# A change to a kernel

A Trainium2 kernel in raw Bass. Each change is traced through the code before it is run; then its result is given, and at the end why.

## The inputs

From the reference program:

~~~python
D_MODEL = 1024
BATCH = 1
SEQ = 256
DEPTH = 2
P_DIM = 256
NORM_EPS = 1e-6
MLA_HEADS = 8
MLA_Q_RANK = 384
MLA_KV_RANK = 256
MLA_NOPE = 64
MLA_ROPE = 32
MLA_V = 64
ROPE_THETA = 10000.0
Q_BLOCK = 128
DIL_CONFIGS = ((128, 1), (512, 4), (2048, 16))
DIL_GROUPS = len(DIL_CONFIGS)
DIL_HEADS_PER_GROUP = 8
DIL_HEADS = DIL_GROUPS * DIL_HEADS_PER_GROUP
DIL_HEAD_DIM = 64
DIL_WIDTH = DIL_HEADS * DIL_HEAD_DIM
D_FF = 3584
N_EXPERTS = 8
TOP_K = 2
D_EXPERT = 3584
N_DENSE_LAYERS = (DEPTH + 1) // 2
N_MOE_LAYERS = DEPTH // 2
IN_WIDTHS = (MLA_Q_RANK, MLA_KV_RANK, MLA_ROPE, DIL_WIDTH, DIL_WIDTH, DIL_WIDTH, D_MODEL, D_MODEL)
D_IN = sum(IN_WIDTHS)
kernel_name = "hybrid_mla_dilated_moe_ple"
_drawn_inputs = setup_inputs
def setup_inputs(seed: int = 0) -> dict:
    key = jax.random.key(seed)
    keys = jax.random.split(key, 32)
    counter = iter(range(32))
    nk = lambda: keys[next(counter)]
    w = lambda shape, fan_in: jax.random.normal(nk(), shape, jnp.float32) * (fan_in ** -0.5)
    gain = lambda shape: 1.0 + 0.05 * jax.random.normal(nk(), shape, jnp.float32)
    start = jax.random.randint(nk(), (BATCH, 1), 0, 1024, dtype=jnp.int32)
    positions = start + jnp.arange(SEQ, dtype=jnp.int32)[None, :]
    return {
        "x": jax.random.normal(nk(), (BATCH, SEQ, D_MODEL), jnp.float32),
        "p": jax.random.normal(nk(), (DEPTH, BATCH, SEQ, P_DIM), jnp.float32),
        "positions": positions,
        "attn_norm": gain((DEPTH, D_MODEL)),
        "w_in": w((DEPTH, D_MODEL, D_IN), D_MODEL),
        "q_norm": gain((DEPTH, MLA_Q_RANK)),
        "w_uq": w((DEPTH, MLA_Q_RANK, MLA_HEADS * (MLA_NOPE + MLA_ROPE)), MLA_Q_RANK),
        "kv_norm": gain((DEPTH, MLA_KV_RANK)),
        "w_ukv": w((DEPTH, MLA_KV_RANK, MLA_HEADS * (MLA_NOPE + MLA_V)), MLA_KV_RANK),
        "w_br_mla": w((DEPTH, MLA_HEADS * MLA_V, D_MODEL), MLA_HEADS * MLA_V),
        "w_br_dil": w((DEPTH, DIL_HEADS_PER_GROUP * DIL_HEAD_DIM, D_MODEL), DIL_HEADS_PER_GROUP * DIL_HEAD_DIM),
        "w_out": w((DEPTH, D_MODEL, D_MODEL), D_MODEL),
        "ffn_norm": gain((DEPTH, D_MODEL)),
        "dense_w_gate": w((N_DENSE_LAYERS, D_MODEL, D_FF), D_MODEL),
        "dense_w_up": w((N_DENSE_LAYERS, D_MODEL, D_FF), D_MODEL),
        "dense_w_down": w((N_DENSE_LAYERS, D_FF, D_MODEL), D_FF),
        "router_w": w((N_MOE_LAYERS, D_MODEL, N_EXPERTS), D_MODEL),
        "router_b": 0.01 * jax.random.normal(nk(), (N_MOE_LAYERS, N_EXPERTS), jnp.float32),
        "moe_w_gate": w((N_MOE_LAYERS, N_EXPERTS, D_MODEL, D_EXPERT), D_MODEL),
        "moe_w_up": w((N_MOE_LAYERS, N_EXPERTS, D_MODEL, D_EXPERT), D_MODEL),
        "moe_w_down": w((N_MOE_LAYERS, N_EXPERTS, D_EXPERT, D_MODEL), D_EXPERT),
        "ple_norm": gain((DEPTH, D_MODEL)),
        "ple_w_gate": w((DEPTH, D_MODEL, D_MODEL), D_MODEL),
        "ple_w_proj": w((DEPTH, P_DIM, D_MODEL), P_DIM),
        "final_norm": gain((D_MODEL,)),
    }
def setup_inputs(seed=0):
    import zlib
    import numpy as np
    out = dict(_drawn_inputs(seed))
    spreads = {}
    factors = {'q_norm': 4.904, 'kv_norm': 3.171, 'router_b': 22.25, 'ple_norm': 3.361}
    for name, (base, spread) in spreads.items():
        noise = np.random.default_rng([zlib.crc32(name.encode()), seed]).standard_normal(out[name].shape)
        drawn = base * np.exp(spread * noise) if base else spread * noise
        out[name] = __import__('jax').numpy.asarray(drawn.astype(out[name].dtype))
    for name, factor in factors.items():
        out[name] = (out[name] * factor).astype(out[name].dtype)
    return out
~~~

## The kernel

This version passes the check below. Parts that the changes do not touch are left out, as marked.

~~~python
from contextlib import ExitStack
import numpy as np
import concourse.bass as bass
from concourse import mybir
F32 = mybir.dt.float32
F32R = mybir.dt.float32r
I32 = mybir.dt.int32
U32 = mybir.dt.uint32
ALU = mybir.AluOpType
ACT = mybir.ActivationFunctionType
AX = mybir.AxisListType
P = 128
D = 1024
S = 256
T = S // P
KD = D // P
CH = 512
EPS = 1e-6
QR, KVR, ROPE, NOPE, VD, MH = 384, 256, 32, 64, 64, 8
HQK = NOPE + ROPE
LAT = QR + KVR
# ... lines 22 to 28 left out
BIG = 1e30
SLAB, UNIT = 2048, 1024
RAW, RING = 6, 4
# ... lines 32 to 38 stand in the diff
PLG0 = [FF0[0] + UPE + 2, FF0[1] + UPE * NE]
S_MOE = FF0[1] // 2
N_SLABS = PLG0[1] // 2 + 4
EV_OPS = [2] * 7 + [4, 4] + [2] * 10
# ... lines 43 to 57 stand in the diff
        return [(2.0 ** (-8.0 / m)) ** (i + 1) for i in range(m)]
# ... lines 59 to 66 stand in the diff
    ctx = ExitStack()
    with ctx:
        ctx.enter_context(nc.allow_non_contiguous_dma(reason="small transposing loads of positions"))
# ... lines 70 to 72 left out
        top = [base]
        def at(name, shape, dtype, offset):
            return nc.alloc_sbuf_tensor_at(name, shape, dtype=dtype, offset=offset)
        def sb(name, shape, dtype=F32):
            n = int(np.prod(shape[1:])) * 4
            t = at(name, shape, dtype, top[0])
            top[0] += (n + 31) // 32 * 32
            return t
        def region(n):
            top[0] = (top[0] + 127) // 128 * 128
            r = top[0]
            top[0] += n
# ... lines 85 to 87 left out
        lo = sb("lo", [P, RING, UNIT], F32R)
        xs = sb("xs", [P, T, D])
        hT_hi = sb("hT_hi", [P, KD, S], F32R)
# ... lines 91 to 96 stand in the diff
        iota = sb("iota", [P, P])
        cmask = sb("cmask", [P, 256])
        dist = sb("dist", [P, DG, 256])
# ... lines 100 to 117 left out
        Dr = region(36864)
        Mr = region(20480)
        Tr = region(20480)
        assert top[0] <= nc.sbuf_usable_end, (top[0], nc.sbuf_usable_end)
        qT = at("qT", [P, 12, S], F32, Dr)
        kT = at("kT", [P, 12, S], F32, Dr + 12288)
        vd = at("vd", [P, T, DW], F32, Dr + 24576)
        qT_lo = at("qT_lo", [P, 12, S], F32R, Dr)
# ... lines 126 to 135 stand in the diff
        vm = at("vm", [P, T, MH, VD], F32, Mr + 16384)
        gates = at("gates", [P, 2, T, D], F32, Mr)
        hnat = at("hnat", [P, T, D], F32, Tr)
        junk = at("junk", [P, 4, CH], F32, Tr + 8192)
        lat = at("lat", [P, T, LAT + ROPE], F32, Tr)
        latT_hi = at("latT_hi", [P, KQ + KKV, S], F32R, Tr + 5376)
        latT_lo = at("latT_lo", [P, KQ + KKV, S], F32R, Tr + 10496)
# ... lines 143 to 146 left out
        qk_hi = [at(f"qk_hi{j}", [P, 2, DG, S], F32R, o) for j, o in enumerate((Tr, qk_odd))]
        dint = at("dint", [P, 256], I32, Mr)
        dand = at("dand", [P, 256], I32, Mr + 1024)
# ... lines 150 to 198 left out
        ps = ctx.enter_context(nc.psum_tensor("ps", [P, 8, CH], F32))
# ... lines 200 to 209 left out
        v_link, g_link = sem("v_link"), sem("g_link")
# ... lines 211 to 220 left out
        class Layer:
            def __init__(self, name, index):
# ... lines 223 to 236 left out
                self.ptev = sem(name + "ptev")
                self.pv = sem(name + "pv")
                self.oev = sem(name + "oev")
                self.otr = sem(name + "otr")
                self.ohi = sem(name + "ohi")
                self.olo = sem(name + "olo")
# ... lines 243 to 258 left out
        (r_w, r_log, r_v, r_sg, r_msk, r_rank, r_np, hn_h, hn_l) = (sem("r_" + n) for n in (
            "w", "log", "v", "sg", "msk", "rank", "np", "hnh", "hnl"))
# ... lines 261 to 263 left out
             "scat", "xadd", "hn"))
        out_done, fin_act, fin_vec = sem("out_done"), sem("fin_act"), sem("fin_vec")
        def tok_blocks(dst, n):
# ... lines 267 to 276 stand in the diff
            return 4 + 2 * (r % 2) if r < 6 else 4
        def pe_blocks(i):
            return ps[:, 4 + 2 * i, :].rearrange("p (t k j) -> p t k j", t=T, j=P)
        groups = [(h, t) for h in range(2) for t in range(T)]
        def pair_of(src, hp):
            return src[:].rearrange("p (m b) s -> p b m s", b=DH // 2)[:, hp]
        def hT_groups(dst):
            return ([dst[:, 4 * h:4 * h + 4, P * t:P * t + P] for h, t in groups],
                    [ps[:, 4 + j, :].rearrange("p (k q) -> p k q", q=P) for j in range(4)])
        def lat_groups(dst):
            ds, banks = [], []
            for t in range(T):
                for k0, n, bank in ((0, KQ, 4 + 2 * t), (KQ, KKV, 5 + 2 * t)):
                    ds.append(dst[:, k0:k0 + n, P * t:P * t + P])
# ... lines 291 to 307 left out
        def _(sp):
# ... lines 309 to 316 left out
            def load(s, src, ds=0):
                sp.wait_ge(lo_done, 2 * s + 2 + ds)
                sp.dma_start(raw[:, s % RAW, :], src).then_inc(raw_in[s % RAW], 16)
# ... lines 320 to 346 left out
        def _(g):
# ... lines 348 to 370 left out
            def load_gain(src):
                g.dma_start(gain[:], src.partition_broadcast(P)).then_inc(gain_in, 16)
# ... lines 373 to 456 left out
        def _(a):
            cur = [0]
            def split_to(n, dyn=0, de=0, kinds=None):
                while cur[0] < n:
                    u = cur[0]
                    s = u // 2
                    if u == 0:
                        a.wait_ge(raw0_in, 16)
                    else:
                        a.wait_ge(raw_in[s % RAW], 16 * (s // RAW + 1) + de)
                    a.wait_ge(used, dyn + u + 1)
                    src, dst = unit_views(u, raw, hi)
                    a.activation(dst, src, ACT.Copy).then_inc(hi_done, 1)
                    cur[0] += 1
            def square_lat(n):
                for j, (src, spare) in enumerate(lat_pairs()):
                    a.activation(spare, src, ACT.Square, accum_out=ss[:, j:j + 1]).then_inc(n.sq, 1)
# ... lines 474 to 482 left out
            def round_groups(trs, his, dsts, banks, base=0):
                for j, (dst, bank) in enumerate(zip(dsts, banks)):
                    a.wait_ge(trs, base + j + 1)
                    a.activation(dst, bank, ACT.Copy).then_inc(his, 1)
            def hT_round(n, h):
                dsts, banks = hT_groups(hT_hi)
                for j in (2 * h, 2 * h + 1):
                    a.wait_ge(n.tr, n.g + j + 1)
                    a.activation(dsts[j], banks[j], ACT.Copy).then_inc(n.hi, 1)
# ... lines 492 to 495 left out
            def done(u, dyn=0):
                a.wait_ge(used, dyn + u + 1 + US0)
            def attn(i, dyn=0, de=0):
                y, b = layers[i], LBASE[i]
                kw = dict(dyn=dyn, de=de)
# ... lines 501 to 515 left out
                for t in range(T):
                    a.activation(lat[:, t, 0:CH], ps[:, 2 + t, :], ACT.Copy, scale=col(y.n1, t)).then_inc(y.ev_act, 1)
# ... lines 518 to 532 left out
                for c in range(2):
# ... lines 534 to 536 left out
                    for t in range(T):
                        a.activation(qnat[:, t, 4 * c:4 * c + 4, :],
                                     ps[:, 2 * ((5 + c) % 2) + t, 0:384].rearrange("p (h d) -> p h d", d=HQK),
                                     ACT.Copy).then_inc(y.ev_act, 1)
                for c in range(2):
# ... lines 542 to 544 left out
                    for t in range(T):
                        v = ps[:, 2 * ((7 + c) % 2) + t, :].rearrange("p (h d) -> p h d", d=NOPE + VD)
                        a.activation(knat[:, t, 4 * c:4 * c + 4, 0:NOPE], v[:, :, 0:NOPE], ACT.Copy).then_inc(y.ev_act, 1)
                        a.activation(vm[:, t, 4 * c:4 * c + 4, :], v[:, :, NOPE:NOPE + VD], ACT.Copy).then_inc(y.ev_act, 1)
                a.wait_ge(y.rope_k, 1)
                def chunk_evac(j):
                    done(b + U_Q + 4 * j + 3)
                    if j >= 2:
                        a.wait_ge(y.tround, CHUNK_ROUND[j - 2] + 1)
                    bank = 2 * ((9 + j) % 2) if j < 3 else 0
# ... lines 555 to 557 left out
                def exps(n):
                    a.wait_ge(y.smax, n + 1)
                    if n >= 4:
                        a.wait_ge(y.oev, n - 3)
                    nh, w = (MLA_BATCHES[n][2], 128 * (MLA_BATCHES[n][0] + 1)) if n < NB_M else (
                        1, 3 * 128 * (DIL_BATCHES[n - NB_M][0] + 1))
# ... lines 564 to 568 left out
                def pt_evac(n):
# ... lines 570 to 572 left out
                    nb = 4 if n < NB_M else 3 * (DIL_BATCHES[n - NB_M][0] + 1)
                    bank = 7 if n < NB_M else 4
                    if nb > 4:
                        a.activation(pT[:, n % 2, 4:nb, :], ps[:, 5, 0:P * (nb - 4)].rearrange("p (b q) -> p b q", q=P), ACT.Copy)
# ... lines 577 to 582 stand in the diff
                def gate_evac(j, func, sig):
                    done(b + U_G + 4 * j + 3)
                    for t in range(T):
                        a.activation(gates[:, j // 2, t, CH * (j % 2):CH * (j % 2) + CH], ps[:, GATE_BANKS[t], :], func,
                                     scale=col(y.n1, t)).then_inc(sig, 1)
                for j in range(3):
                    split_to(b + U_Q + 4 * j + 7, **kw)
                    chunk_evac(j)
                for j in range(3, 6):
                    u, n = b + U_Q + 4 * j, 2 * (j - 3)
                    split_to(u + 6, **kw)
# ... lines 594 to 596 left out
                    split_to(u + 7, **kw)
                    chunk_evac(j)
                    split_to(u + 8, **kw)
                    exps(n + 1)
                    pt_evac(n)
                split_to(b + U_G + 5, **kw)
# ... lines 603 to 605 left out
                split_to(b + U_G + 7, **kw)
                for n in range(NB_M, NB + 1):
                    x = FILL_AT.get(n, 0)
                    if n < NB:
                        exps(n)
                    if x % 4 == 3 and x < 16:
# ... lines 612 to 635 stand in the diff
                if i == 1:
                    split_to(b + U_O + 7, **kw)
                    ple_turn_hi(1)
                split_to(b + U_O + 8, **kw)
                square(y.n2, 0)
                if i == 0:
                    split_to(b + U_FF + 2)
                hT_round(y.n2, 0)
                split_to(b + U_FF + (3 if i == 0 else 2), **kw)
                square(y.n2, 1)
                hT_round(y.n2, 1)
            def ple_turn_hi(i):
                y = layers[i]
                a.wait_ge(y.ptr2, 1)
                a.activation(tok_blocks(peT_hi, 2), pe_blocks(i), ACT.Copy).then_inc(y.phi, 1)
# ... lines 651 to 657 left out
            def proj_out(c):
                done(PROJ0[1] + c)
                for t in range(T):
                    a.activation(pp[c][:, t, :], ps[:, PROJ_BANKS[c][t], :], ACT.Copy).then_inc(layers[1].pout, 1)
# ... lines 662 to 665 left out
                a.activation(f_sig[:, 0, :], ps[:, 0, :], ACT.Sigmoid, scale=col(layers[0].n2, 0))
                a.activation(f_sig[:, 1, :], ps[:, 1, :], ACT.Sigmoid, scale=col(layers[0].n2, 1)).then_inc(f_sigd, 1)
            def f_round(n):
# ... lines 669 to 678 stand in the diff
                cur[0] = ub
                split_to(ub + 5, dj, dr)
                f_round(j + 1)
# ... lines 682 to 685 left out
            cur[0] = b + 80
# ... lines 687 to 711 left out
            for t in range(T):
                a.activation(hn_hi[:, t, :], hnat[:, t, :], ACT.Copy, scale=col(n2, t)).then_inc(hn_h, 1)
# ... lines 714 to 721 left out
            with a.Fori(0, npv) as q:
                dq = q * (UPE * NE)
                rq = q * (16 * 7 * NE)
                def gather_round(ex):
                    a.wait_ge(e_gath, ex + 1)
                    a.activation(hs_hi[:], ps[:, 6:8, :].rearrange("p b (k s) -> p (b k) s", s=P),
                                 ACT.Copy).then_inc(e_hsh, 1)
                def step(ub, dyn, dr, ch, ex, first=False, sel_t=False, ysc=(), gath=None):
# ... lines 730 to 735 left out
                    a.activation(eaT_hi[:], ps[:, 6, :].rearrange("p (k s) -> p k s", s=P), ACT.Copy).then_inc(e_hi, 1)
# ... lines 737 to 741 left out
                    if sel_t:
                        a.wait_ge(e_st, ex + 1)
                        a.activation(selT[:], ps[:, 7, 0:S], ACT.Copy)
                        a.activation(gslot[:], ps[:, 7, S:S + 1], ACT.Copy).then_inc(e_stev, 1)
# ... lines 746 to 750 left out
                def y_round(c, u, dyn, ex):
                    done(u, dyn)
                    a.wait_ge(e_stev, ex + 1)
                    a.activation(y_hi[:, CH * c:CH * c + CH], ps[:, 4 + c, :], ACT.Copy, scale=gslot[:, 0:1]).then_inc(e_yhi, 1)
# ... lines 755 to 780 left out
                a.activation(eaT_hi[:], ps[:, 6, :].rearrange("p (k s) -> p k s", s=P), ACT.Copy).then_inc(e_hi, 1)
# ... lines 782 to 786 left out
            kw = dict(dyn=dyn, de=de)
# ... lines 788 to 800 left out
            for t in range(T):
                m = hnat[:, t, 0:CH]
                a.activation(m, m, ACT.Copy, scale=col(nfin, t)).then_inc(fin_act, 1)
        @block.vector
        def _(v):
            cur = [0]
# ... lines 807 to 811 left out
            def split_to(n, dyn=0):
                while cur[0] < n:
                    u = cur[0]
                    v.wait_ge(hi_done, dyn + u + 1)
                    src, h = unit_views(u, raw, hi)
                    _, dst = unit_views(u, raw, lo)
                    v.tensor_tensor(dst, src, h, ALU.subtract).then_inc(lo_done, 1)
                    cur[0] += 1
            def done(u, dyn=0):
                v.wait_ge(used, dyn + u + 1 + US0)
# ... lines 822 to 847 left out
            def rest_groups(his, los, hi_d, lo_d, banks, base=0):
                for j, (h, l, bank) in enumerate(zip(hi_d, lo_d, banks)):
                    v.wait_ge(his, base + j + 1)
                    v.tensor_tensor(l, bank, h, ALU.subtract).then_inc(los, 1)
            def hT_rest(n, h):
                his, (los, banks) = hT_groups(hT_hi)[0], hT_groups(hT_lo)
                for j in (2 * h, 2 * h + 1):
                    v.wait_ge(n.hi, n.g + j + 1)
                    v.tensor_tensor(los[j], banks[j], his[j], ALU.subtract).then_inc(n.lo, 1)
# ... lines 857 to 893 left out
            def attn(i, dyn=0):
# ... lines 895 to 921 left out
                def round_rest(r, dst, rr):
                    v.wait_ge(y.tround, r + 1)
                    b0 = round_banks(r)
                    if dst == "qk":
                        d = qT[:, 4 * rr:4 * rr + 4, :] if rr < 3 else kT[:, 4 * (rr - 3):4 * (rr - 3) + 4, :]
                        v.tensor_copy(d.rearrange("p k (t j) -> p t k j", t=T), pair_blocks(b0)).then_inc(y.tevac, 1)
                    else:
                        d = (qmT if dst == "mq" else kmT)[0:HQK, 4 * rr:4 * rr + 4, :]
                        v.tensor_copy(d.rearrange("p k (t j) -> p t k j", t=T), pair_blocks(b0, HQK)).then_inc(y.tevac, 1)
# ... lines 931 to 954 left out
                def normalise(n):
                    v.wait_ge(y.pv, n + 1)
                    o = ps[:, 6, :]
                    if n < NB_M:
                        t, h0, nh = MLA_BATCHES[n]
                        dst = o_mla[:, t, h0 * 64:(h0 + nh) * 64]
                    else:
                        (t, h0), nh = DIL_BATCHES[n - NB_M], 1
                        dst = o_dil[:, t, h0 * 64:(h0 + nh) * 64]
                    link(v.reciprocal(rsum[:, n % 4, 0:nh], sums[:, n % 4, 0:nh]))
                    v.tensor_tensor(dst.rearrange("p (h d) -> p h d", d=64),
                                    o[:, 0:64 * nh].rearrange("p (h d) -> p h d", d=64),
                                    rsum[:, n % 4, 0:nh].unsqueeze(2).to_broadcast([P, nh, 64]),
                                    ALU.mult).then_inc(y.oev, 1)
                def rest_pair(hp):
                    for m, (src, dst) in enumerate(((qT, qT_lo), (kT, kT_lo))):
# ... lines 971 to 980 stand in the diff
                    for dst, rr in ROUNDS_AFTER[j]:
                        round_rest(r, dst, rr)
                        r += 1
                for j in range(3, 6):
# ... lines 985 to 990 left out
                    round_rest(j + 3, "qk", j - 1)
# ... lines 992 to 996 left out
                round_rest(9, "qk", 5)
                split_to(b + U_G + 5, dyn)
                normalise(5)
                rest_pair(0)
                split_to(b + U_G + 7, dyn)
                for n in range(NB_M, NB + 2):
                    if n < NB:
# ... lines 1004 to 1020 stand in the diff
                        dst = merged[:, t, CH * c:CH * c + CH] if n < 2 else gv
                        v.tensor_tensor(dst, gv, ps[:, BRANCH_BANKS[n][t], :], ALU.mult).then_inc(y.ev_vec, 1)
# ... lines 1023 to 1027 left out
                def merged_rest(h):
                    his, (los, banks) = hT_groups(hT_hi)[0], hT_groups(hT_lo)
                    for j in (2 * h, 2 * h + 1):
# ... lines 1031 to 1047 stand in the diff
                gain_ready(y.n2)
                add_and_gain(i, y.n2, 0, 0)
                if i == 1:
                    v.wait_ge(rw_in, 32)
                    link(v.tensor_copy(rw_hl[:, :, 0, :], rw[:]))
                    v.tensor_tensor(rw_hl[:, :, 1, :], rw[:], rw_hl[:, :, 0, :], ALU.subtract).then_inc(r_w, 1)
                    split_to(b + U_O + 7, dyn)
                    ple_turn_lo(1)
                split_to(b + U_O + 8, dyn)
                if i == 0:
                    split_to(b + U_FF + 2)
                hT_rest(y.n2, 0)
                split_to(b + U_FF + (3 if i == 0 else 2), dyn)
                done(b + U_O + 7)
# ... lines 1062 to 1067 left out
            def ple_turn_lo(i):
                y = layers[i]
                v.wait_ge(y.phi, 1)
                v.tensor_tensor(tok_blocks(peT_lo, 2), pe_blocks(i), tok_blocks(peT_hi, 2), ALU.subtract).then_inc(y.plo, 1)
# ... lines 1072 to 1092 left out
            def f_rest():
                v.tensor_tensor(tok_blocks(faT_lo, 4), pair_blocks(6), tok_blocks(faT_hi, 4), ALU.subtract).then_inc(f_lo, 1)
            def f_add(c, bank=4):
                for t in range(T):
                    m = xs[:, t, CH * c:CH * c + CH]
# ... lines 1098 to 1113 stand in the diff
                    f_add(1)
                split_to(ub + 5, dj)
                v.wait_ge(f_hi, n)
# ... lines 1117 to 1121 left out
                done(ub + 5, dj)
                f_add(0)
                split_to(ub + 12, dj)
                done(ub + 9, dj)
# ... lines 1126 to 1165 left out
            v.scalar_tensor_tensor(out=hn_lo[:, 0, :], in0=hnat[:, 0, :], scalar=col(n2, 0), in1=hn_hi[:, 0, :],
                                   op0=ALU.mult, op1=ALU.subtract).then_inc(hn_l, 1)
# ... lines 1168 to 1179 left out
            v.tensor_tensor(dv[:], mx8[:, :, 0], mx8[:, :, 1], ALU.subtract).then_inc(r_v, 1)
# ... lines 1181 to 1202 left out
            v.scalar_tensor_tensor(out=hn_lo[:, 1, :], in0=hnat[:, 1, :], scalar=col(n2, 1), in1=hn_hi[:, 1, :],
                                   op0=ALU.mult, op1=ALU.subtract).then_inc(hn_l, 1)
# ... lines 1205 to 1207 left out
            with v.Fori(0, npv) as q:
# ... lines 1209 to 1213 left out
                def y_rest(c, ex):
                    v.wait_ge(e_yhi, ex * 2 + (c + 1))
                    v.scalar_tensor_tensor(out=y_lo[:, CH * c:CH * c + CH], in0=ps[:, 4 + c, :], scalar=gslot[:, 0:1],
                                           in1=y_hi[:, CH * c:CH * c + CH], op0=ALU.mult, op1=ALU.subtract).then_inc(e_ylo, 1)
# ... lines 1218 to 1229 left out
                def step(ub, dyn, ch, ex, ysc=(), scat=False, sel_next=None, gath=None):
# ... lines 1231 to 1236 left out
                    v.tensor_tensor(eaT_lo[:], ps[:, 6, :].rearrange("p (k s) -> p k s", s=P), eaT_hi[:],
                                    ALU.subtract).then_inc(e_lo, 1)
# ... lines 1239 to 1276 left out
                v.tensor_tensor(eaT_lo[:], ps[:, 6, :].rearrange("p (k s) -> p k s", s=P), eaT_hi[:],
                                ALU.subtract).then_inc(e_lo, 1)
# ... lines 1279 to 1314 left out
            v.wait_ge(nfin.rs, nfin.k + 1)
            for t in range(T):
                m = hnat[:, t, CH:D]
# ... lines 1318 to 1324 stand in the diff
                wl = lo[:, u % RING, 0:nk * w].rearrange("p (k n) -> p k n", k=nk)
# ... lines 1326 to 1338 stand in the diff
                for h in range(units):
                    if ready and h % 2 == 0:
# ... lines 1341 to 1343 left out
                    unit(u + h, dyn, l_hi, l_lo, (nku, w), nku * h, outs, 0, h == 0, h == units - 1)
            def turn_tiles(src, trs, ready, base, which=(0, 1, 2, 3)):
                for j in which:
                    h, t = groups[j]
                    pe.wait_ge(ready, base + j + 1)
                    for k in range(4):
                        ins = pe.transpose(ps[:, 4 + j, P * k:P * k + P], src[:, t, CH * h + P * k:CH * h + P * k + P], ident[:])
# ... lines 1351 to 1353 left out
            def attn(i, dyn=0):
# ... lines 1355 to 1370 left out
                def evacuated(n):
                    pe.wait_ge(y.ev_act, EV_ACT[n])
# ... lines 1373 to 1395 left out
                def turn_round(r, dst, rr):
                    if r >= 2:
                        pe.wait_ge(y.tevac, r if r > 6 else r - 1)
                    if dst == "qk":
                        evacuated(9 + rr)
                        src = [[chunk[:, rr % 2, t, P * k:P * k + P] for k in range(4)] for t in range(T)]
                    elif dst == "mq":
                        pe.wait_ge(y.rope_q, 1)
                        src = [[qnat[:, t, 4 * rr + k, :] for k in range(4)] for t in range(T)]
                    else:
                        evacuated(8)
                        pe.wait_ge(y.rope_k, 1)
                        src = [[knat[:, t, 4 * rr + k, :] for k in range(4)] for t in range(T)]
# ... lines 1409 to 1413 left out
                def scores(n):
                    if n >= 2:
                        pe.wait_ge(y.smax, n - 1)
                    if n == NB_M:
                        pe.wait_ge(y.ptev, NB_M)
# ... lines 1419 to 1425 left out
                    else:
                        t, h = DIL_BATCHES[n - NB_M]
# ... lines 1428 to 1437 left out
                    ins.then_inc(y.score, 1)
                def turn_probs(n):
                    pe.wait_ge(y.prob, n + 1)
                    if n >= 1:
                        pe.wait_ge(y.ptev, n)
                    nb = 4 if n < NB_M else 3 * (DIL_BATCHES[n - NB_M][0] + 1)
                    bank = 7 if n < NB_M else 4
                    for k in range(nb):
                        ins = pe.transpose(ps[:, bank + k // 4, P * (k % 4):P * (k % 4) + P], pr[:, n % 2, P * k:P * k + P], ident[:])
                    ins.then_inc(y.ptr, 1)
                def values(n):
                    pe.wait_ge(y.ptev, n + 1)
                    if n >= 1:
                        pe.wait_ge(y.oev, n)
                    if n < NB_M:
                        t, h0, nh = MLA_BATCHES[n]
                        for h in range(nh):
                            for k in range(t + 1):
                                ins = pe.matmul(ps[:, 6, 64 * h:64 * h + 64], pT[:, n % 2, (t + 1) * h + k, :],
                                                vm[:, k, h0 + h, :], start=(k == 0), stop=(k == t))
                    else:
                        t, h = DIL_BATCHES[n - NB_M]
                        for m in range(DG):
                            for k in range(t + 1):
                                hd = 64 * (m * DH + h)
                                ins = pe.matmul(ps[:, 6, 0:64], pT[:, n % 2, (t + 1) * m + k, :],
                                                vd[:, k, hd:hd + 64], start=(m == 0 and k == 0),
                                                stop=(m == DG - 1 and k == t))
                    ins.then_inc(y.pv, 1)
                def fill_unit(x):
                    if x < 16:
                        if x % 4 == 0 and x:
# ... lines 1470 to 1483 stand in the diff
                    n = 9 + j
                    evacuated(n - 2)
                    cols(b + U_Q + 4 * j, dyn, hT_hi, hT_lo, (2 * (n % 2), 2 * (n % 2) + 1))
                    for dst, rr in ROUNDS_AFTER[j]:
                        turn_round(r, dst, rr)
                        r += 1
                for j in range(3, 6):
                    evacuated((10, 12, 13)[j - 3])
                    for h in range(4):
                        unit(b + U_Q + 4 * j + h, dyn, hT_hi, hT_lo, (2, CH), 2 * h, (0, 1), 0, h == 0, h == 3)
                        if h == 2:
                            turn_round(j + 3, "qk", j - 1)
                        if h % 2 == 1:
# ... lines 1497 to 1501 left out
                            if n >= 1:
                                turn_probs(n - 1)
                            if n >= 2:
                                values(n - 2)
                pe.wait_ge(y.smax, NB_M)
                fill_unit(0)
                turn_probs(5)
                values(4)
                turn_round(9, "qk", 5)
                fill_unit(1)
                values(5)
                fill_unit(2)
# ... lines 1514 to 1549 stand in the diff
                    if h == 1:
                        turn_tiles(merged, y.mtr, y.madd, 0, (2, 3))
                    if h == 2:
                        pe.wait_ge(y.mlo, 4)
                    unit(b + U_O + h, dyn, hT_hi, hT_lo, (2, CH), 2 * h, (0, 1), 0, h == 0, h == 3)
                pe.wait_ge(y.ev_vec, 8)
                for h in range(4):
                    if i == 1 and h == 1:
                        ple_turn(1)
                    if h == 2:
                        x_turn(y.n2, 0)
                    unit(b + U_O + 4 + h, dyn, hT_hi, hT_lo, (2, CH), 2 * h, (2, 3), 0, h == 0, h == 3)
            def ple_turn(i):
                y = layers[i]
                pe.wait_ge(p_in, 16 * (i + 1))
                for t in range(T):
                    for k in range(2):
                        ins = pe.transpose(ps[:, 4 + 2 * i, PD * t + P * k:PD * t + P * k + P], pnat[:, t, P * k:P * k + P], ident[:])
                ins.then_inc(y.ptr2, 1)
            def ple_proj(i, c):
                unit(PROJ0[i] + c, 0, peT_hi, peT_lo, (2, CH), 0, PROJ_BANKS[c] if i == 1 else (2 - 2 * c, 3 - 2 * c),
                     0, True, True)
            pe.wait_ge(const_ok, 1)
            attn(0)
            b = FF0[0]
# ... lines 1575 to 1583 stand in the diff
                    for k in range(4):
                        ins = pe.transpose(ps[:, 6 + t, P * k:P * k + P], f_act[:, t, P * k:P * k + P], ident[:])
                ins.then_inc(f_tr, 1)
            def half(u, dyn, outs, h, lh, ll):
                for m in range(2):
                    unit(u + m, dyn, lh, ll, (2, CH), 4 * h + 2 * m, outs, 0, h == 0 and m == 0, h == 1 and m == 1)
            with pe.Fori(0, NF - 1) as j:
                ub, dj = b + 8, j * UPF
                pe.wait_ge(f_t1, j + 1)
                unit(ub, dj, hT_hi, hT_lo, (2, CH), 0, (0, 1), 0, True, False)
                unit(ub + 1, dj, hT_hi, hT_lo, (2, CH), 2, (0, 1), 0, False, False)
                f_turn(j + 1)
                unit(ub + 2, dj, hT_hi, hT_lo, (2, CH), 4, (0, 1), 0, False, False)
# ... lines 1597 to 1624 left out
            for h in range(2):
                pe.wait_ge(n2.lo, n2.g + 2 * h + 2)
                for k in range(4 * h, 4 * h + 4):
                    for t in range(T):
                        ah, al = hT_hi[:, k, P * t:P * t + P], hT_lo[:, k, P * t:P * t + P]
# ... lines 1630 to 1749 left out
def weight_stream(w):
    stream = np.zeros((N_SLABS, P, SLAB), np.float32)
    at = [0]
    def put(block):
        k, n = block.shape[0] // P, block.shape[1]
        stream[at[0], :, 0:k * n].reshape(P, k, n)[:] = block.reshape(k, P, n).transpose(1, 0, 2)
        at[0] += 1
# ... lines 1757 to 1760 left out
    def gemm_cols(m, c0, width=CH):
        for h in range(2):
            put(m[CH * h:CH * h + CH, c0:c0 + width])
    def attn(i):
        m = w["w_in"][i]
        put(m[0:CH, 0:CH])
        put(m[:, CH:LAT + ROPE])
        put(m[CH:D, 0:CH])
        c0 = LAT + ROPE
        for j in range(3):
            gemm_cols(m, c0 + 2 * DW + CH * j)
        for c in range(2):
            put_columns(w["w_uq"][i][:, 384 * c:384 * c + 384])
        put_columns(w["w_ukv"][i])
        for j in range(6):
# ... lines 1776 to 1784 stand in the diff
        steps = [(e, f) for e in experts for f in range(NF)]
        for n in range(len(steps) + 1):
            if n < len(steps):
                (g, u, _), f = steps[n]
# ... lines 1789 to 1791 left out
            if n > 0:
                (_, _, d), fd = steps[n - 1]
                put(d[CH * fd:CH * fd + CH, 0:CH])
# ... lines 1795 to 1810 left out
def kernel(**inputs):
# ... lines 1812 to 1817 left out
    for name, a in laid.items():
        arrays[f"in_{name}"] = a
        args.append(nc.dram_tensor(f"in_{name}", a.shape, mybir.dt.from_np(a.dtype), kind="ExternalInput").ap())
    args.append(nc.dram_tensor("out_x", (1, S, D), F32, kind="ExternalOutput").ap())
# ... lines 1822 to 1824 left out
~~~

## The check

Each version is built for the chip and then run in the instruction-level simulator with its race detector on. The run must end, and the outputs must be finite and agree with the reference within bounds. A version can fail by a data race, a semaphore race, a deadlock, NaN or inf, wrong values, a read of memory that it has not written, or a refusal by the build. The simulator fills memory that was never written with NaN and refuses most reads of bytes that still belong to an earlier tile. The race detector takes semaphore waits and drains, with what follows from them, as order. Queue order serves between TensorE's matmuls and transposes, except in the row-tile case below; on another engine it does not order a compute instruction's write after an earlier compute instruction's read, whatever the distance. It also counts as data races, when nothing orders them, two engines on one PSUM bank and 32-partition quadrant, reads included; two matmuls from different row tiles of one tiling mode into one bank and quadrant; and two Pool instructions in which different Q7 cores both read or both write the same 16 partitions, the cores being counted from each operand's start partition. A wait on an engine's compute instruction covers its earlier compute instructions. Most reads of SBUF or PSUM bytes last written under another tensor's name are refused, padding included.

## Change 1, to the kernel above

~~~diff
--- before.py
+++ after.py
@@ -32,7 +32,9 @@
 UPF = 12
 UPE = UPF * NF
 U_L0, U_L1, U_L0B, U_V, U_UQ, U_UKV, U_Q, U_K = 0, 2, 4, 6, 18, 22, 24, 36
-U_G, U_BM, U_BD, U_O, U_FF = 48, 64, 68, 72, 80
+U_G, U_B, U_O, U_FF = 48, 64, 72, 80
+BRANCH_UNITS = [(0, 0), (0, 1), (1, 0), (2, 0), (1, 1), (2, 1), (3, 0), (3, 1)]
+BRANCH_LAST = [U_B + BRANCH_UNITS.index((n, 1)) for n in range(4)]
 LBASE = [0, U_FF + UPE + 10]
 FF0 = [LBASE[0] + U_FF, LBASE[1] + U_FF + 2]
 PROJ0 = [FF0[0] + UPE - 4, FF0[1] - 2]
@@ -43,15 +45,16 @@
 GATE_BANKS = (2, 3)
 RANK = 6
 PROJ_BANKS = ((4, 5), (2, 3))
-BRANCH_BANKS = ((2, 3), (0, 1), (6, 7), (2, 3))
+BRANCH_BANKS = ((2, 3), (0, 1), (7, 4), (2, 3))
 EV_ACT = [sum(EV_OPS[:n + 1]) for n in range(19)]
 MLA_BATCHES = [(0, 0, 4), (0, 4, 4), (1, 0, 2), (1, 2, 2), (1, 4, 2), (1, 6, 2)]
 DIL_BATCHES = [(t, h) for h in range(DH) for t in range(T)]
 NB_M = len(MLA_BATCHES)
 NB = NB_M + len(DIL_BATCHES)
-FILL_AT = {n: n - 3 for n in range(NB_M, NB_M + 13)}
-FILL_AT.update({NB_M + 14 + k: 16 + k for k in range(3)})
-OM_AT = NB_M + 13
+FILL_AT = {n: n - 3 for n in range(NB_M, NB_M + 14)}
+FILL_AT.update({NB_M + 15: 17, NB_M + 16: 18})
+OM_AT = {NB_M + 2: (0, 3), NB_M + 5: (3, 6), NB_M + 6: (6, 8)}
+OD_AT = {NB_M + 9: 0, NB_M + 12: 1, NB_M + 15: 2, NB_M + 17: 3}
 SPLIT_AT = {NB_M + 1: 1, NB_M + 4: 2, NB_M + 8: 3}
 def alibi_slopes(n):
     def pow2(m):
@@ -59,8 +62,8 @@
     c = 2 ** int(np.floor(np.log2(n)))
     s = pow2(n) if c == n else pow2(c) + pow2(2 * c)[0::2][:n - c]
     return sorted(s, reverse=True)
-ROUNDS_AFTER = [[], [("qk", 0), ("mq", 0), ("mq", 1)], [("qk", 1), ("mk", 0), ("mk", 1)]]
-CHUNK_ROUND = [0, 3, 6, 7, 8, 9]
+ROUNDS_AFTER = [[("mq", 0), ("mq", 1)], [("qk", 0), ("mk", 0)], [("qk", 1), ("mk", 1)]]
+CHUNK_ROUND = [2, 4, 6, 7, 8, 9]
 SLOPES = alibi_slopes(DG * DH)
 def trunk_kernel(nc, x, p, positions, attn_norm, q_norm, kv_norm, ffn_norm, router_w, router_b, ple_norm,
                  final_norm, stream, out):
@@ -91,6 +94,7 @@
         hT_lo = sb("hT_lo", [P, KD, S], F32R)
         gain = sb("gain", [P, D])
         glat = sb("glat", [P, LAT])
+        om_at = top[0]
         o_mla = sb("o_mla", [P, T, 512])
         o_dil = sb("o_dil", [P, T, 512])
         ident = sb("ident", [P, P])
@@ -126,10 +130,10 @@
         kT_lo = at("kT_lo", [P, 12, S], F32R, Dr + 12288)
         qnat = at("qnat", [P, T, MH, HQK], F32, Dr + 6144)
         knat = at("knat", [P, T, MH, HQK], F32, Dr + 12288)
-        omT_hi = at("omT_hi", [P, 4, 2, S], F32R, Dr)[:, :, 0, :]
-        omT_lo = at("omT_lo", [P, 4, 2, S], F32R, Dr + 12288)[:, :, 0, :]
-        odT_hi = at("odT_hi", [P, 4, S], F32R, Dr + 8192)
-        odT_lo = at("odT_lo", [P, 4, S], F32R, Dr + 20480)
+        omT_hi = at("omT_hi", [P, T * 4, P], F32R, Mr + 16384)
+        omT_lo = at("omT_lo", [P, T * 4, P], F32R, om_at)
+        odT_hi = at("odT_hi", [P, 4, S], F32R, Dr)
+        odT_lo = at("odT_lo", [P, 4, S], F32R, Dr + 12288)
         merged = at("merged", [P, T, D], F32, Dr + 24576)
         qmT = at("qmT", [P, MH, S], F32, Mr)
         kmT = at("kmT", [P, MH, S], F32, Mr + 8192)
@@ -267,10 +271,10 @@
             return dst[:, 0:n, :].rearrange("p k (t j) -> p t k j", t=T)
         def pair_blocks(b0, rows=P):
             return ps[0:rows, b0:b0 + 2, :].rearrange("p t (k j) -> p t k j", j=P)
-        def od_half(dst, g):
-            return dst[:, 2 * g:2 * g + 2, :].rearrange("p k (t j) -> p t k j", t=T)
-        def od_blocks(g):
-            return ps[:, 7 - 3 * g, :].rearrange("p (t k j) -> p t k j", t=T, j=P)
+        def om_blocks(c0, c1):
+            return ps[:, 6, P:P + P * (c1 - c0)].rearrange("p (c j) -> p c j", j=P)
+        def od_block():
+            return ps[:, 5, S:2 * S]
         def score_bank(n):
             return 2 + n % 2 if n < NB_M else (7, 0)[n % 2]
         def round_banks(r):
@@ -577,6 +581,12 @@
                     m = min(nb, 4)
                     a.activation(pT[:, n % 2, 0:m, :], ps[:, bank, 0:P * m].rearrange("p (b q) -> p b q", q=P),
                                  ACT.Copy).then_inc(y.ptev, 1)
+                def om_round(c0, c1):
+                    a.wait_ge(y.otr, [c for c, _ in OM_AT.values()].index(c0) + 1)
+                    a.activation(omT_hi[:, c0:c1, :], om_blocks(c0, c1), ACT.Copy).then_inc(y.ohi, 1)
+                def od_round(k):
+                    a.wait_ge(y.otr, len(OM_AT) + k + 1)
+                    a.activation(odT_hi[:, k, :], od_block(), ACT.Copy).then_inc(y.ohi, 1)
                 def round_pair(hp):
                     for m, src in enumerate((qT, kT)):
                         a.activation(qk_hi[hp % 2][:, m], pair_of(src, hp), ACT.Copy).then_inc(y.qk_hi, 1)
@@ -612,24 +622,24 @@
                         gate_evac(x // 4, ACT.Copy, y.ev_act)
                     if n > NB_M:
                         pt_evac(n - 1)
-                    if n == OM_AT:
-                        a.wait_ge(y.otr, 1)
-                        a.activation(tok_blocks(omT_hi, 4), pair_blocks(2), ACT.Copy).then_inc(y.ohi, 1)
+                    if n - 1 in OM_AT:
+                        om_round(*OM_AT[n - 1])
+                    if n - 1 in OD_AT:
+                        od_round(OD_AT[n - 1])
                     if n in FILL_AT:
                         split_to(b + U_G + FILL_AT[n] + 5, **kw)
                     if n in SPLIT_AT:
                         round_pair(SPLIT_AT[n])
-                for k in range(2):
-                    a.wait_ge(y.otr, k + 2)
-                    a.activation(od_half(odT_hi, k), od_blocks(k), ACT.Copy).then_inc(y.ohi, 1)
                 a.wait_ge(y.ev_act, EV_ACT[18])
                 for k in range(2):
                     for t in range(T):
                         a.activation(gates[:, k, t, :], gates[:, k, t, :], ACT.Sigmoid).then_inc(y.gsig, 1)
-                    split_to(b + U_BD + 4 + k, **kw)
+                    if k == 0:
+                        od_round(3)
+                    split_to(b + U_B + 8 + k, **kw)
                 his, banks = hT_groups(hT_hi)
                 for h in range(2):
-                    split_to(b + U_BD + 6 + 2 * h, **kw)
+                    split_to(b + U_B + 10 + 2 * h, **kw)
                     for j in (2 * h, 2 * h + 1):
                         a.wait_ge(y.mtr, j + 1)
                         a.activation(his[j], banks[j], ACT.Copy).then_inc(y.mhi, 1)
@@ -669,10 +679,10 @@
                 a.wait_ge(f_tr, n)
                 a.activation(tok_blocks(faT_hi, 4), pair_blocks(6), ACT.Copy).then_inc(f_hi, 1)
             split_to(b + 7)
+            ple_turn_hi(0)
             scale_ready(layers[0].n2)
             f_sigmoid(b + 3, 0, 0)
             split_to(b + 8)
-            ple_turn_hi(0)
             with a.Fori(0, NF - 1) as j:
                 ub = b + 8
                 dj, dr = j * UPF, j * 16
@@ -971,10 +981,13 @@
                         v.wait_ge(y.qk_hi, 2 * hp + m + 1)
                         v.tensor_tensor(pair_of(dst, hp), pair_of(src, hp), qk_hi[hp % 2][:, m],
                                         ALU.subtract).then_inc(y.qk_lo, 1)
-                def omT_rest():
-                    v.wait_ge(y.ohi, 1)
-                    v.tensor_tensor(tok_blocks(omT_lo, 4), pair_blocks(2), tok_blocks(omT_hi, 4),
+                def om_rest(c0, c1):
+                    v.wait_ge(y.ohi, [c for c, _ in OM_AT.values()].index(c0) + 1)
+                    v.tensor_tensor(omT_lo[:, c0:c1, :], om_blocks(c0, c1), omT_hi[:, c0:c1, :],
                                     ALU.subtract).then_inc(y.olo, 1)
+                def od_rest(k):
+                    v.wait_ge(y.ohi, len(OM_AT) + k + 1)
+                    v.tensor_tensor(odT_lo[:, k, :], od_block(), odT_hi[:, k, :], ALU.subtract).then_inc(y.olo, 1)
                 r = 0
                 for j in range(3):
                     split_to(b + U_Q + 4 * j + 7, dyn)
@@ -1004,17 +1017,16 @@
                         prep(n)
                     if n >= NB_M + 2:
                         normalise(n - 2)
-                    if n == OM_AT:
-                        omT_rest()
+                    if n - 1 in OM_AT:
+                        om_rest(*OM_AT[n - 1])
+                    if n - 1 in OD_AT:
+                        od_rest(OD_AT[n - 1])
                     if n - 1 in SPLIT_AT:
                         rest_pair(SPLIT_AT[n - 1])
                     if n - 1 in FILL_AT:
                         split_to(b + U_G + FILL_AT[n - 1] + 5, dyn)
-                for k in range(2):
-                    v.wait_ge(y.ohi, k + 2)
-                    v.tensor_tensor(od_half(odT_lo, k), od_blocks(k), od_half(odT_hi, k), ALU.subtract).then_inc(y.olo, 1)
                 def branch(n, c):
-                    done(b + U_BM + 2 * n + 1)
+                    done(b + BRANCH_LAST[n])
                     for t in range(T):
                         v.wait_ge(y.gsig, 2 * (n // 2) + t + 1)
                         gv = gates[:, n // 2, t, CH * c:CH * c + CH]
@@ -1031,17 +1043,18 @@
                         v.wait_ge(y.mhi, j + 1)
                         v.tensor_tensor(los[j], banks[j], his[j], ALU.subtract).then_inc(y.mlo, 1)
                 branch(0, 0)
-                split_to(b + U_BD + 4, dyn)
+                od_rest(3)
+                split_to(b + U_B + 8, dyn)
                 branch(1, 1)
-                split_to(b + U_BD + 5, dyn)
+                split_to(b + U_B + 9, dyn)
                 branch(2, 0)
                 merge(0)
-                split_to(b + U_BD + 6, dyn)
+                split_to(b + U_B + 10, dyn)
                 merged_rest(0)
-                split_to(b + U_BD + 7, dyn)
+                split_to(b + U_B + 11, dyn)
                 branch(3, 1)
                 merge(1)
-                split_to(b + U_BD + 8, dyn)
+                split_to(b + U_B + 12, dyn)
                 merged_rest(1)
                 split_to(b + U_O + 6, dyn)
                 done(b + U_O + 3)
@@ -1098,16 +1111,19 @@
                     ins = v.scalar_tensor_tensor(out=m, in0=ps[:, bank + t, :], scalar=r2[:, t:t + 1], in1=m,
                                                  op0=ALU.mult, op1=ALU.add)
                 ins.then_inc(f_xadd, 1)
+            split_to(b + 7)
+            ple_turn_lo(0)
             split_to(b + 8)
             v.wait_ge(f_sigd, 1)
             f_gate()
+            split_to(b + 11)
             done(b + 7)
             v.wait_ge(f_t1, 1)
             f_up()
-            ple_turn_lo(0)
             v.wait_ge(layers[0].n2.rs, layers[0].n2.k + 1)
             def f_step(ub, dj, n, first):
-                cur[0] = ub
+                if not first:
+                    cur[0] = ub
                 split_to(ub + 3, dj)
                 if not first:
                     done(ub - 1, dj)
@@ -1318,7 +1334,9 @@
                 v.tensor_scalar(m, m, col(nfin, t), None, ALU.mult).then_inc(fin_vec, 1)
         @block.tensor
         def _(pe):
-            def unit(u, dyn, l_hi, l_lo, dims, k0, outs, c0, first, last):
+            def token_block(src, k, t):
+                return src[:, k, P * t:P * t + P]
+            def unit(u, dyn, l_hi, l_lo, dims, k0, outs, c0, first, last, tile=token_block):
                 nk, w = dims
                 pe.wait_ge(hi_done, dyn + u + 1)
                 wh = hi[:, u % RING, 0:nk * w].rearrange("p (k n) -> p k n", k=nk)
@@ -1326,13 +1344,13 @@
                 for kk in range(nk):
                     for t, bank in enumerate(outs):
                         o = ps[:, bank, c0:c0 + w]
-                        ah, al = l_hi[:, k0 + kk, P * t:P * t + P], l_lo[:, k0 + kk, P * t:P * t + P]
+                        ah, al = tile(l_hi, k0 + kk, t), tile(l_lo, k0 + kk, t)
                         pe.matmul(o, ah, wh[:, kk, :], start=(first and kk == 0), stop=False)
                         pe.matmul(o, al, wh[:, kk, :], start=False, stop=False)
                 pe.wait_ge(lo_done, dyn + u + 1 + LO0)
                 for kk in range(nk):
                     for t, bank in enumerate(outs):
-                        ins = pe.matmul(ps[:, bank, c0:c0 + w], l_hi[:, k0 + kk, P * t:P * t + P], wl[:, kk, :],
+                        ins = pe.matmul(ps[:, bank, c0:c0 + w], tile(l_hi, k0 + kk, t), wl[:, kk, :],
                                         start=False, stop=(last and kk == nk - 1))
                 ins.then_inc(used, 1)
             def cols(u, dyn, l_hi, l_lo, outs, w=CH, nku=2, units=4, ready=None, turn_between=None):
@@ -1470,14 +1488,26 @@
                             evacuated(14 + x // 4)
                         unit(b + U_G + x, dyn, hT_hi, hT_lo, (2, CH), 2 * (x % 4), GATE_BANKS, 0, x % 4 == 0, x % 4 == 3)
                     else:
-                        k = x - 16
-                        unit(b + U_BM + k, dyn, omT_hi, omT_lo, (2, CH), 2 * (k % 2), BRANCH_BANKS[k // 2], 0, k % 2 == 0, k % 2 == 1)
-                def o_dil_turn(g):
+                        branch_unit(x - 16)
+                def branch_unit(j):
+                    n, h = BRANCH_UNITS[j]
+                    if n < 2:
+                        unit(b + U_B + j, dyn, omT_hi, omT_lo, (2, CH), 2 * h, BRANCH_BANKS[n], 0, h == 0, h == 1,
+                             lambda src, k, t: src[:, 4 * t + k, :])
+                    else:
+                        unit(b + U_B + j, dyn, odT_hi, odT_lo, (2, CH), 2 * h, BRANCH_BANKS[n], 0, h == 0, h == 1)
+                def o_mla_turn(c0, c1):
+                    pe.wait_ge(y.oev, NB_M)
+                    pe.wait_ge(y.olo, [c for c, _ in OM_AT.values()].index(c0))
+                    for c in range(c0, c1):
+                        ins = pe.transpose(ps[:, 6, P * (1 + c - c0):P * (2 + c - c0)],
+                                           o_mla[:, c // 4, P * (c % 4):P * (c % 4) + P], ident[:])
+                    ins.then_inc(y.otr, 1)
+                def o_dil_turn(k):
+                    pe.wait_ge(y.oev, NB_M + 4 * k + 4)
+                    pe.wait_ge(y.olo, len(OM_AT) + k)
                     for t in range(T):
-                        for m in range(2):
-                            k = 2 * g + m
-                            ins = pe.transpose(ps[:, 7 - 3 * g, P * (2 * t + m):P * (2 * t + m) + P],
-                                               o_dil[:, t, P * k:P * k + P], ident[:])
+                        ins = pe.transpose(ps[:, 5, S + P * t:S + P * t + P], o_dil[:, t, P * k:P * k + P], ident[:])
                     ins.then_inc(y.otr, 1)
                 r = 0
                 for j in range(3):
@@ -1514,36 +1544,35 @@
                 for n in range(NB_M, NB + 2):
                     if n < NB:
                         scores(n)
-                    if n == OM_AT:
-                        evacuated(18)
-                        for t in range(T):
-                            for m in range(4):
-                                ins = pe.transpose(ps[:, 2 + t, P * m:P * m + P], o_mla[:, t, P * m:P * m + P], ident[:])
-                        ins.then_inc(y.otr, 1)
+                    if n == NB:
+                        turn_probs(n - 1)
                     if n in FILL_AT:
                         x = FILL_AT[n]
                         if x == 16:
-                            pe.wait_ge(y.olo, 1)
+                            evacuated(18)
+                            pe.wait_ge(y.olo, len(OM_AT))
                         if x == 18:
                             pe.wait_ge(y.smax, NB)
                         fill_unit(x)
-                    if NB_M < n <= NB:
+                    if NB_M < n < NB:
                         turn_probs(n - 1)
                     if n >= NB_M + 2:
                         values(n - 2)
-                    if n == NB:
-                        o_dil_turn(0)
-                pe.wait_ge(y.oev, NB)
-                o_dil_turn(1)
-                fill_unit(19)
-                pe.wait_ge(y.olo, 2)
-                unit(b + U_BD, dyn, odT_hi, odT_lo, (2, CH), 0, BRANCH_BANKS[2], 0, True, False)
-                pe.wait_ge(y.olo, 3)
-                unit(b + U_BD + 1, dyn, odT_hi, odT_lo, (2, CH), 2, BRANCH_BANKS[2], 0, False, True)
+                    if n in OM_AT:
+                        o_mla_turn(*OM_AT[n])
+                    if n in OD_AT and n <= NB:
+                        o_dil_turn(OD_AT[n])
+                pe.wait_ge(y.ptev, NB)
+                pe.wait_ge(y.olo, len(OM_AT) + 3)
+                branch_unit(3)
+                o_dil_turn(3)
+                branch_unit(4)
+                pe.wait_ge(y.olo, len(OM_AT) + 4)
+                branch_unit(5)
                 pe.wait_ge(y.ev_vec, 2)
-                unit(b + U_BD + 2, dyn, odT_hi, odT_lo, (2, CH), 0, BRANCH_BANKS[3], 0, True, False)
+                branch_unit(6)
                 turn_tiles(merged, y.mtr, y.madd, 0, (0, 1))
-                unit(b + U_BD + 3, dyn, odT_hi, odT_lo, (2, CH), 2, BRANCH_BANKS[3], 0, False, True)
+                branch_unit(7)
                 pe.wait_ge(y.ev_vec, 4)
                 pe.wait_ge(y.mlo, 2)
                 for h in range(4):
@@ -1575,9 +1604,9 @@
             n2 = layers[0].n2
             pe.wait_ge(layers[0].ev_vec, 10)
             cols(b, 0, hT_hi, hT_lo, (0, 1), ready=(n2.lo, n2.g), turn_between=(1, n2, 1))
+            ple_turn(0)
             pe.wait_ge(layers[0].ev_vec, 12)
             cols(b + 4, 0, hT_hi, hT_lo, (2, 3))
-            ple_turn(0)
             def f_turn(n):
                 pe.wait_ge(f_actd, n)
                 for t in range(T):
@@ -1776,9 +1805,12 @@
             gemm_cols(m, c0 + CH * j)
         for j in range(4):
             gemm_cols(m, c0 + 3 * DW + CH * j)
-        for name in ("w_br_mla", "w_br_dil"):
-            for c in range(2):
-                put(w[name][i][:, CH * c:CH * c + CH])
+        blocks = []
+        for n, h in BRANCH_UNITS:
+            m = w[("w_br_mla", "w_br_dil")[n // 2]][i]
+            blocks.append(m[256 * h:256 * h + 256, CH * (n % 2):CH * (n % 2) + CH])
+        for first, second in zip(blocks[0::2], blocks[1::2]):
+            put(np.concatenate([first, second]))
         for c in range(2):
             gemm_cols(w["w_out"][i], CH * c)
     def ffn(experts, before_last_down=None):
~~~

### Trace

1. Hunks in order.
- Constants: `U_B`, `BRANCH_UNITS`, `BRANCH_LAST` replace `U_BM`/`U_BD`. `BRANCH_BANKS[2]` goes from (6,7) to (7,4). The consecutive range of `FILL_AT` runs one trip longer. `OM_AT` becomes a dict and `OD_AT` is new. `ROUNDS_AFTER` and `CHUNK_ROUND` are reordered.
- Buffers: `omT_hi` at Mr+16384 (over `vm`), `omT_lo` at `om_at` (over `o_mla`), `odT_hi`/`odT_lo` at Dr and Dr+12288 (over `qT_lo`/`kT_lo`).
- PSUM views: `om_blocks` is bank 6 from column 128; `od_block` is bank 5, columns 256 to 511.
- ScalarE: `om_round`, `od_round`, incrementing `ohi`. VectorE: `om_rest`, `od_rest`, incrementing `olo`.
- `ple_turn_hi(0)`, `ple_turn_lo(0)` and `ple_turn(0)` move earlier, and `f_step` sets `cur` only when not first.
- TensorE: a `tile` argument on `unit`, `branch_unit`, `o_mla_turn`, `o_dil_turn`, and a reordered tail. The host stream packs branch blocks in pairs.

2. Sizes and aliases. `omT_hi` is 8·128·4 = 4096 bytes, so Mr+16384 to Mr+20480 fits the region, and `gates` ends at Mr+16384. `omT_lo` block c lies at byte 512c, exactly the `o_mla` chunk that `o_mla_turn` transposes for that c (t = c//4, column 128·(c%4)). It is written after `ohi`, which follows `otr`, which follows that transpose. `vm` is last read by `values(5)`; `o_mla_turn` waits `oev` at `NB_M`, past `pv`. These overlays close.

3. `odT_hi[:, k]` is 1024 bytes at Dr+1024k, which is slot k of `qT_lo`. `pair_of` gives pair hp slots hp, 4+hp and 8+hp. Pair 0 serves heads 0 and 1, batches 6 to 9. `od_round(0)` runs on ScalarE at n = 16, after those scores. For k = 1 (pair 1, batches 10 to 13) the round is at n = 19. Slot reuse is late enough.

4. Counts. NB_M = 6, NB = 22. `OM_AT` is {8: (0,3), 11: (3,6), 12: (6,8)}; `OD_AT` is {15: 0, 18: 1, 21: 2, 23: 3}. ScalarE goes to n = 22 and VectorE to n = 23, each testing n-1, so k = 3 is never met in a loop. TensorE excludes it by `n <= NB`. All three do k = 3 explicitly afterwards. `otr`, `ohi` and `olo` each count three om steps and then four od steps, in one order. The counts agree.

5. Could the new waits cycle? At TensorE n = 12, `o_mla_turn(6, 8)` waits `olo` 2. That comes from VectorE n = 12, after `normalise(10)`, which needs `values(10)`, issued earlier in TensorE n = 12. ScalarE's `om_round(3, 6)` at n = 12 needs `pt_evac(11)`, hence `turn_probs(11)`, also issued earlier. Fill 16 is at n = 19 and waits `olo` 3, reached at VectorE n = 13. No cycle appears.

6. Bank 6 is now shared: `values(n)` writes columns 0 to 63 for dilated batches, `normalise(n)` reads them on VectorE, and the om transposes write columns 128 and up. What orders these? TensorE at n = 8 issues `scores(8)`, `fill_unit(5)`, `turn_probs(7)`, `values(6)`, then `o_mla_turn(0, 3)`.
- `values(6)` waits `y.oev` 6, writes `ps[:, 6, 0:64]` and raises `pv` to 7.
- `o_mla_turn` waits `pe.wait_ge(y.oev, NB_M)`, that is 6, already satisfied, and `olo` 0, which is no wait.
- It then transposes into `ps[:, 6, P:4P]` at once.
- VectorE at n = 8 runs `normalise(6)`: `v.wait_ge(y.pv, n + 1)`, that is 7, then a `tensor_tensor` reading `ps[:, 6, :]` columns 0 to 63, raising `oev` to 7.

The VectorE read follows `values(6)` but is tied neither before nor after the three transposes. Ordering the read before them would need `oev` 7, and the wait asks for 6. Ordering it after them would need `otr`, and of TensorE's semaphores `normalise` waits only on `pv`. Both cover all 128 partitions of bank 6. The Trainium skill's PSUM page says a TensorE write and a VectorE read of one bank and quadrant collide even at disjoint columns, and tells authors to guard by bank, not address.

7. Could an indirect wait order step 6? Between `values(6)` and the transposes TensorE waits on nothing else. The waits earlier in trip 8 cannot imply `normalise(6)`, since it needs `pv` 7 from that same trip. The conflict stands whatever the omitted lines hold, because the turn, `values` and `normalise` are printed in full.

8. The readers next. ScalarE at n = 9 runs `pt_evac(8)` and then `om_round(0, 3)`, which waits `otr` 1 and reads bank 6. TensorE at n = 9 issues `turn_probs(8)` and then `values(7)`, which waits `ptev` 8 (from `pt_evac(7)`) and `oev` 7 (from `normalise(6)`). Neither covers `om_round`, which comes later on ScalarE. So `values(7)` writes bank 6 columns 0 to 63 against a ScalarE read of columns 128 to 511. That is a second conflict of the same kind. VectorE's `om_rest(0, 3)` follows `normalise(7)` in trip 9. TensorE's `values(8)` in trip 10 waits `oev` 8, set by `normalise(7)`, which precedes `om_rest`, so this read is not covered by that wait either.

9. Bank 5. Batch idx = n-6 with t = 1 uses six blocks, two of them in bank 5. For k = 0, `turn_probs(14)` has idx 8, t = 0, so bank 5 is idle: `turn_probs(14)` waited `ptev` 14, covering `pt_evac(13)`. That one closes. For k = 1, n = 18: `turn_probs(17)` has idx 11, t = 1, and writes bank 5. `values(16)` waits only `ptev` 17, i.e. `pt_evac(16)`, and `oev` 16. `o_dil_turn(1)` waits `oev` 14 and `olo` 4, neither of which follows `pt_evac(17)`. ScalarE's `pt_evac(17)` reads `ps[:, 5, 0:256]` while the transposes write columns 256 to 511: a third conflict. For k = 2, `turn_probs(20)` has idx 14, t = 0, and is quiet.

10. Remaining places. `BRANCH_LAST` is U_B + 1, 4, 5 and 7, matching the ends of the n groups. The host packs 256 rows per block, two per slab, and `unit` reads 2·512 columns per unit, so the layouts agree. The `tile` lambda indexes `4 * t + k`, matching `omT` block c. `ple_turn(0)` writes bank 4 after the first ffn columns; the left-out lines around x_turn and the x tiles decide its neighbours, and no finding is drawn there. Operands are legal: ScalarE and VectorE read PSUM and write SBUF.

11. Weighing. Aliases, counts, waits and stream layout hold. Bank 6 at trip 8 of layer 0 is the earliest fault and exists on every schedule, since no semaphore relates `normalise(6)` to `o_mla_turn(0, 3)`. The trip 9 and trip 18 conflicts follow it. The columns are disjoint, so values would probably come out finite, but the detector counts banks. The forecast is a data race on a PSUM bank.

Verdict before the run: it fails with a data race (chance of passing: 5 in 100).

### Result

The version failed with a data race.

~~~text
PsumBankConflict: PSUM bank conflict (core 0): DVE READ(ps) and the earlier PE WRITE(ps) both use PSUM bank 6, partitions 0-31, and nothing orders them: the earlier instruction is PE instruction #908 and engine DVE is only synchronized with PE instructions through #905.
Prior Instruction I-6585 :  PE Matmult out=[dt.float32@ps_set+3456:[[4096, 128], [1, 128]]] in=[dt.float32@ident_59_set:[[128, 128], [1, 128]], dt.float32@o_mla_57_set+256:[[1024, 128], [1, 128]]] start_tensor_calc=True stop_tensor_calc=True is_transpose=True tile_size=(128, 128) tile_position=(0, 0)  update:S[l0otr]++1
Current Instruction I-3348 : DVE TensorTensor wait:S[v_link]>=36 out=[dt.float32@o_dil_58_set:[[1024, 128], [1, 64]]] in=[dt.float32@ps_set+3072:[[4096, 128], [1, 64]], dt.float32@rsum_78_set+8:[[16, 128], [1, 1], [0, 64]]] op=AluOpType.mult  update:S[l0oev]++1
~~~

## Trying a fix

Step 6 found this fault: PE #908 is the last transpose of `o_mla_turn(0, 3)`, columns 384 up of bank 6; the DVE read is `normalise(6)`, synchronized only through #905, the end of `values(6)`. Steps 8 and 9 name its siblings on banks 6 and 5.

~~~diff
--- before.py
+++ after.py
@@ -55,5 +55,5 @@
 FILL_AT.update({NB_M + 15: 17, NB_M + 16: 18})
 OM_AT = {NB_M + 2: (0, 3), NB_M + 5: (3, 6), NB_M + 6: (6, 8)}
-OD_AT = {NB_M + 9: 0, NB_M + 12: 1, NB_M + 15: 2, NB_M + 17: 3}
+OD_AT = {NB_M + 9: 0, NB_M + 11: 1, NB_M + 15: 2, NB_M + 17: 3}
 SPLIT_AT = {NB_M + 1: 1, NB_M + 4: 2, NB_M + 8: 3}
 def alibi_slopes(n):
@@ -1016,8 +1016,8 @@
                     if n < NB:
                         prep(n)
+                    if n - 1 in OM_AT:
+                        om_rest(*OM_AT[n - 1])
                     if n >= NB_M + 2:
                         normalise(n - 2)
-                    if n - 1 in OM_AT:
-                        om_rest(*OM_AT[n - 1])
                     if n - 1 in OD_AT:
                         od_rest(OD_AT[n - 1])
@@ -1557,7 +1557,10 @@
                     if NB_M < n < NB:
                         turn_probs(n - 1)
+                    if n - 1 in OM_AT:
+                        pe.wait_ge(y.olo, list(OM_AT).index(n - 1) + 1)
                     if n >= NB_M + 2:
                         values(n - 2)
                     if n in OM_AT:
+                        pe.wait_ge(y.oev, n - 1)
                         o_mla_turn(*OM_AT[n])
                     if n in OD_AT and n <= NB:
~~~

Waiting for `oev` n - 1 puts `normalise(n - 2)` before the om transposes, and the `olo` wait puts both readers before the next `values`. That wait would deadlock unless `om_rest` ran before `normalise`, hence the swap. The second od turn moves to trip 17, where bank 5 is quiet; its readers finish before `turn_probs(19)`. The recounted chains have no cycle. What remains is a hidden fault in the moved ple turns or left-out overlays. Chance of passing: 76 in 100.

The patched version passed the check.

The check found no bank conflict in this version, on banks 5 and 6 included; it was not run on a chip. The order of the second od turn's readers before `turn_probs(19)` runs through `prob`, whose increment stands in left-out lines of `exps`. The patch cures the fault. It gives up overlap: `values(7)`, `values(10)` and `values(11)` now wait for `om_rest`. No run tested the `OD_AT` move alone. By the code, trip 18 could stay instead, with `ptev` 18 before `o_dil_turn(1)` and `olo` 5 before `turn_probs(19)`; that form was not run.

## Why change 1 failed

The deciding rule, in the message and the Trainium skill's PSUM page, is that two engines may not use one bank and quadrant at once, disjoint columns included. The page says such an overlap on a chip raises `PSUM_COLLISION` and mostly corrupts the read, so a run on a chip can give wrong values too. In the kernel before the change, these transposes went to banks 2 and 3, away from `normalise`.

The trace in hindsight. Step 6 decided it; step 7 rightly ruled out an indirect order.

Step 9 is right on the turn for k = 1 but does not follow its read-out. In the failing version `turn_probs(19)`, t = 1, writes bank 5 in trip 20 after waiting `prob` 20 and `ptev` 19. Both come from ScalarE instructions ahead of `od_round(1)` in trip 19 (for `prob` this rests on left-out lines of `exps`), so by the code neither that read nor `od_rest(1)` is ordered before the write. For k = 0 and k = 2, `pt_evac(15)` and `pt_evac(21)`, which read what `turn_probs(15)` and `turn_probs(21)` write, come before `od_round(0)` and `od_round(2)`, so those reads follow the writes (the wait itself is likely among the left-out lines of `pt_evac`).

The second faults of steps 8 and 9 hold by the code, but no run showed them alone. The patched version has none of them: `olo` waits hold `values` in the trips after an om turn, and the k = 1 turn in trip 17 is read out by trip 18. Step 10 left the moved `ple_turn(0)` open on omitted lines; the patched version keeps that move, which the check accepts.

To carry over. When an access is placed in spare columns of a PSUM bank that another engine uses, list every reader and writer of that bank per trip. Check that each pair on different engines that shares a 32-partition quadrant is ordered, by a wait or by what follows from waits, both before the new write and after its read-out, since disjoint columns do not help. Before adding such a wait, check that the instruction it waits for does not itself stand behind the one being held.
